# A change to a kernel

A Trainium2 kernel in raw Bass for eight cores. Each change is traced through the code before it is run; then its result is given, and at the end why.

## The inputs

From the reference program:

~~~python
D_MODEL = 1024
BATCH = 4
SEQ = 4096
DEPTH = 1
HGRN_HEADS = 4
HGRN_KEY_DIM = 128
HGRN_VAL_DIM = (D_MODEL // 2) // HGRN_HEADS
HGRN_KEY_WIDTH = HGRN_HEADS * HGRN_KEY_DIM
HGRN_WIDTH = HGRN_HEADS * HGRN_VAL_DIM
CHUNK = 64
POOL_WINDOWS = (2, 4, 8, 16)
POOL_GROUPS = len(POOL_WINDOWS)
POOL_WIDTH = D_MODEL - HGRN_WIDTH
POOL_GROUP_DIM = POOL_WIDTH // POOL_GROUPS
POOL_MAX_W = max(POOL_WINDOWS)
MIX_WIDTH = HGRN_WIDTH + POOL_WIDTH
IN_WIDTH = 2 * HGRN_KEY_WIDTH + 2 * HGRN_WIDTH + POOL_WIDTH
MEM_LEN = 256
XATTN_HEADS = 4
XATTN_HEAD_DIM = D_MODEL // XATTN_HEADS
D_FF = 4 * D_MODEL
EPS = 1e-6
def setup_inputs(seed: int = 0) -> dict:
    key = jax.random.key(seed)
    ks = jax.random.split(key, 24)
    f32 = jnp.float32
    def dense(k, shape, fan_in):
        return jax.random.normal(k, shape, f32) * (fan_in ** -0.5)
    def gain(k, shape):
        return 1.0 + 0.02 * jax.random.normal(k, shape, f32)
    return {
        "x": jax.random.normal(ks[0], (BATCH, SEQ, D_MODEL), f32),
        "mem": jax.random.normal(ks[1], (BATCH, MEM_LEN, D_MODEL), f32),
        "norm_mix_g": gain(ks[2], (DEPTH, D_MODEL)),
        "w_in": dense(ks[3], (DEPTH, D_MODEL, IN_WIDTH), D_MODEL),
        "lb_logits": 0.5 * jax.random.normal(ks[4], (DEPTH + 1, HGRN_KEY_WIDTH), f32),
        "hgrn_norm_g": gain(ks[5], (DEPTH, HGRN_HEADS, HGRN_VAL_DIM)),
        "w_pool": dense(ks[6], (DEPTH, POOL_GROUPS, POOL_GROUP_DIM, POOL_GROUP_DIM), POOL_GROUP_DIM),
        "pool_scale": gain(ks[7], (DEPTH, POOL_WIDTH)),
        "w_out": dense(ks[8], (DEPTH, MIX_WIDTH, D_MODEL), MIX_WIDTH),
        "norm_x_g": gain(ks[9], (DEPTH, D_MODEL)),
        "norm_mem_g": gain(ks[10], (DEPTH, D_MODEL)),
        "w_xq": dense(ks[11], (DEPTH, D_MODEL, XATTN_HEADS, XATTN_HEAD_DIM), D_MODEL),
        "w_xk": dense(ks[12], (DEPTH, D_MODEL, XATTN_HEADS, XATTN_HEAD_DIM), D_MODEL),
        "w_xv": dense(ks[13], (DEPTH, D_MODEL, XATTN_HEADS, XATTN_HEAD_DIM), D_MODEL),
        "w_xo": dense(ks[14], (DEPTH, XATTN_HEADS, XATTN_HEAD_DIM, D_MODEL), D_MODEL),
        "norm_ffn_g": gain(ks[15], (DEPTH, D_MODEL)),
        "w_ff1": dense(ks[16], (DEPTH, D_MODEL, D_FF), D_MODEL),
        "w_ff2": dense(ks[17], (DEPTH, D_FF, D_MODEL), D_FF),
        "final_norm_g": gain(ks[18], (D_MODEL,)),
    }
~~~

## The kernel

This version passes the check below. Parts that the changes do not touch are left out, as marked.

~~~python
import contextlib
import numpy as np
import concourse.bass as bass
import concourse.mybir as mybir
from concourse.bass_utils import run_bass_kernel_spmd
F32 = mybir.dt.float32
BF16 = mybir.dt.bfloat16
AF = mybir.ActivationFunctionType
ALU = mybir.AluOpType
AX = mybir.AxisListType
D = 1024
NTOK = 2048
# ... lines 13 to 15 left out
NORMS = (["P0", "P1", "P2", "P3", "M", "m0", "m1", "m2", "m3"] + [f"X{a}" for a in range(4)]
         + [f"F{a}" for a in range(4)] + [f"Z{a}" for a in range(4)])
NI = {n: i for i, n in enumerate(NORMS)}
GAIN = {"P": G_MIX, "M": G_MEM, "m": G_MIX, "X": G_X, "F": G_FFN, "Z": G_FIN}
XT = [1, 2, 3, 0]
MSLOT = {0: 1, 1: 2, 2: 0, 3: 1}
XSLOT = {0: 3, 1: 2, 2: 0, 3: 1}
IN_P, IN_F, IN_Q, IN_G, IN_V, OUT0 = 0, 1, 2, 3, 4, 5
# ... lines 24 to 27 left out
def build_program():
    nc = bass.Bass("TRN2", target_bir_lowering=False, dynamic_dma_scratch_size=4096)
    def din(name, shape):
        return nc.dram_tensor(name, list(shape), F32, kind="ExternalInput").ap()
    x_d = din("x", [4, 128, 8, 512])
    xp_d = din("xp", [4, 128, 8, 512])
# ... lines 34 to 36 left out
    w_xq_d = din("w_xq", [2, 128, 8, 512])
    w_xk_d = din("w_xk", [2, 128, 8, 512])
    w_xv_d = din("w_xv", [2, 128, 8, 512])
    w_xo_d = din("w_xo", [2, 128, 8, 512])
# ... lines 41 to 51 left out
    a_d = nc.dram_tensor("a_spill", [128, 8192], BF16, kind="Internal").ap()
    vo_d = nc.dram_tensor("vo_spill", [128, 8192], BF16, kind="Internal").ap()
    es = contextlib.ExitStack()
    with es:
        def sb(name, shape, dt):
            return es.enter_context(nc.sbuf_tensor("sb_" + name, list(shape), dt))
        def sem(name):
            return nc.alloc_semaphore(name=name)
        wreg = sb("wreg", [128, 7, 8, 512], BF16)
        xt = sb("xt", [128, 4, 8, 512], F32)
        scr = sb("scr", [128, 23168], F32)
        ident = sb("ident", [128, 128], BF16)
        ones = sb("ones", [128, 128], BF16)
# ... lines 65 to 70 left out
        psc = sb("psc", [128, 4], F32)
# ... lines 72 to 77 left out
        def view(off, nbytes, dtype=F32, pattern=None, **kw):
            ap = scr[:, int(off * 256):int(off * 256) + nbytes // 4]
            if dtype == BF16:
                ap = ap.bitcast(BF16)
            return ap if pattern is None else ap.rearrange(pattern, **kw)
        def xview(off, nbytes, dtype=F32, pattern=None, **kw):
            ap = xt[:, 3].rearrange("p k t -> p (k t)")[:, int(off * 256):int(off * 256) + nbytes // 4]
            if dtype == BF16:
                ap = ap.bitcast(BF16)
            return ap if pattern is None else ap.rearrange(pattern, **kw)
        hT = [view(8 * i, 8192, BF16, "p (k t) -> p k t", k=8) for i in range(2)]
# ... lines 89 to 96 left out
        th = view(60.5, 8192, F32, "p (h t) -> p h t", h=4)
# ... lines 98 to 100 left out
        sq = [view(80.5 + i, 1024, BF16) for i in range(2)]
        kd = view(82.5, 2048, BF16, "p (h t) -> p h t", h=2)
        kdT = view(84.5, 2048, BF16, "p (h n k) -> p h n k", h=2, n=4)
# ... lines 104 to 107 left out
        sT = xview(8, 2048, BF16, "p (h t) -> p h t", h=2)
        osq = xview(10, 2048, BF16, "p (h t) -> p h t", h=2)
        wps = xview(10, 1024, BF16, "p (g c) -> p g c", g=4)
        sbf = xview(12, 2048, BF16, "p (h n c) -> p h n c", h=2, n=4)
        wst = xview(14, 2048, F32, "p (g c) -> p g c", g=4)
        ones512 = view(57, 1024, BF16)
        Dp = [Db[:, 0], Db[:, 1], view(86.5, 2048), view(88.5, 2048)]
        memT = xview(0, 8192, F32, "p (k m) -> p k m", k=8)
# ... lines 116 to 132 stand in the diff
        pe_f = [view(48 + 4 * i, 4096, F32, "p (h m) -> p h m", h=4) for i in range(2)]
        pn = [view(56 + 2 * i, 2048, BF16, "p (h m) -> p h m", h=4) for i in range(2)]
        hf = [view(o, 8192, BF16, "p (k t) -> p k t", k=8) for o in (16, 24, 40, 68.5)]
        uT = hT
        rtmp = [view(76.5, 2048), view(78.5, 2048), view(82.5, 2048)]
        ffw = [wreg[:, i] for i in range(7)] + [unit(32), unit(48), unit(60.5)]
# ... lines 139 to 144 stand in the diff
        def spread(ap, n, w):
            return ap.rearrange("p (c o) -> p c o", o=1).to_broadcast([128, n, w])
        psum = es.enter_context(nc.psum_tensor("psum", [128, 8, 512], F32))
        bank = [psum[:, b, :] for b in range(8)]
        bank_bf = [psum[:, b, :].bitcast(BF16) for b in range(8)]
        NB = 7
        full = [sem(f"bank_full{b}") for b in range(8)]
        x_in = [[sem(f"x_in{s}_{c}") for c in range(4)] for s in range(4)]
        w_in = [sem(f"w_in{i}") for i in range(5)]
        wo_in = [sem(f"w_out_in{i}") for i in range(2)]
        kv_in = {n: [sem(f"{n}_in{i}") for i in range(2)] for n in ("xq", "xk", "xv", "xo")}
        ff_in = [sem(f"ff_in{i}") for i in range(16)]
        c_in = [sem(f"const_in{i}") for i in range(5)]
# ... lines 158 to 164 stand in the diff
        xs_out = [sem(f"x_spilled{c}") for c in range(4)]
        y_out = [sem(f"y_out{c}") for c in range(4)]
        s_set = sem("ones_set")
# ... lines 168 to 173 stand in the diff
        s_rs = sem("norm_rs")
        s_hT = sem("hT")
        s_th = sem("tanh_f")
        s_ln = sem("log_f")
        s_scan = sem("scan")
# ... lines 179 to 189 left out
        s_kd = sem("kd")
        s_kdT = sem("kdT")
        s_va = sem("v_act")
        s_vd = sem("v_dve")
        s_sT = sem("sT")
# ... lines 195 to 205 left out
        s_wps = sem("wps")
# ... lines 207 to 209 left out
        s_kva = sem("kv_act")
        s_kvd = sem("kv_dve")
# ... lines 212 to 220 left out
        def hT_n(n, kc=7):
            return 8 * NI[n] + kc + 1
# ... lines 223 to 249 left out
        def pe_prog(pe):
# ... lines 251 to 253 left out
            def take(key, name, *read):
                i = place.get(name, 0)
                place[name] = i + 1
                b = ring[name][i % len(ring[name])]
                for s, n in emptied[b]:
                    pe.wait_ge(s, n)
                emptied[b] = list(read)
                n_full[b] += 1
                fills[key] = (b, n_full[b])
                return b
            def need_hT(n, kc=7):
                pe.wait_ge(s_hT, hT_n(n, kc))
            def sums(n, kc):
                w = 256 if n == "M" else 512
                if kc == 0 and NI[n] > 0:
# ... lines 269 to 277 stand in the diff
                    ins = pe.matmul(bank[b], w[:, kc, c0:c0 + 128], src[:, kc, :], start=(kc == 0), stop=(kc == 7))
                ins.then_inc(full[b], 1)
            def in_w(u):
                pe.wait_ge(w_in[u], 16)
                return wreg[:, u]
            def f_proj(T, h, name):
                proj(("f", T, h), name, (s_th, 4 * T + h + 1), in_w(IN_F), 128 * h, hT[T % 2])
            def v_proj(T, n, name):
                w = in_w(IN_V)
                b = take(("v", T, n), name, ((s_vd if n % 2 else s_va), 2 * T + n // 2 + 1))
                for kc in range(8):
                    ins = pe.matmul(bank[b], hT[T % 2][:, kc, 128 * n:128 * n + 128], w[:, kc, :], start=(kc == 0),
                                    stop=(kc == 7))
                ins.then_inc(full[b], 1)
# ... lines 292 to 294 left out
            def kd_T(T, p, name):
                b = take(("kdT", T, p), name, (s_kdT, 2 * T + p + 1))
                if T < 4:
                    pe.wait_ge(s_ke, 2 * T + p + 1)
                else:
                    pe.wait_ge(s_kd, 2 * (T - 4) + p + 1)
# ... lines 301 to 307 stand in the diff
                pe.wait_ge(s_kdT, 2 * T + p + 1)
                b = take(("pf", T, p), "P", (s_stp, 4 * T + 2 * p + 2))
                for hh in range(2):
                    h = 2 * p + hh
                    for n in range(4):
                        ins = pe.matmul(bank[b][:, 128 * hh:128 * hh + 128], kdT[:, hh, n, :],
                                        vtok[:, n, 128 * h:128 * h + 128], start=(n == 0), stop=(n == 3))
                ins.then_inc(full[b], 1)
            pe.wait_ge(s_set, 1)
            for kc in range(8):
                sums("P0", kc)
            for i in range(3):
# ... lines 320 to 341 stand in the diff
                for kc in range(8):
                    ins = pe.matmul(bank[b][:, 16 * g:16 * g + 16], w[:, kc, 128 * g:128 * g + 128], hT[1][:, kc, 496:512],
                                    start=(kc == 0), stop=(kc == 7))
            ins.then_inc(full[b], 1)
            need_hT("M")
            def kv_proj(nm, w, place0):
                for jp in range(4):
                    if jp % 2 == 0:
                        pe.wait_ge(kv_in[nm][jp // 2], 16)
                    b = take((nm, jp), "P", ((s_kvd if jp % 2 else s_kva), place0 + jp // 2 + 1))
                    for jj in range(2):
                        j4 = (2 * jp + jj) % 4
                        for kc in range(8):
# ... lines 355 to 392 stand in the diff
                bb = [take(("p", m, g), "G", (s_pb, 4 * m + g + 1)) for g in range(3)]
                for kc in range(8):
                    need_hT(f"m{m}", kc)
                    for g in range(3):
                        ins = pe.matmul(bank[bb[g]], w[:, kc, 128 * g:128 * g + 128], src[:, kc, :], start=(kc == 0),
                                        stop=(kc == 7))
                        if kc == 7:
                            ins.then_inc(full[bb[g]], 1)
                proj(("p", m, 3), "G", (s_pb, 4 * m + 4), w, 384, src)
            def scores(m, h, name):
# ... lines 403 to 406 left out
                for n in range(4):
                    lo = 128 * n
# ... lines 409 to 422 left out
            def chain(m, p):
# ... lines 424 to 427 left out
                for n in range(4):
                    lo = 128 * n
# ... lines 430 to 453 left out
            def out_proj(m, dc, name):
# ... lines 455 to 459 left out
                for kc in (4, 5, 6, 7, 0, 1, 2, 3):
                    if kc >= 4:
                        pe.wait_ge(s_pw, pw[m, kc - 4, "pooled"])
                        src = pooled[m % 2][:, kc - 4, :]
                    else:
                        pe.wait_ge(s_mix, 4 * m + kc + 1)
                        src = mixL[:, kc, :]
                    ins = pe.matmul(bank[b], w[:, kc, c0:c0 + 128], src, start=(kc == 4), stop=(kc == 3))
                ins.then_inc(full[b], 1)
            def body(i):
# ... lines 470 to 472 left out
                nxt = f"m{i + 1}" if i < 3 else "X0"
# ... lines 474 to 514 left out
                sums(nxt, 7)
                if back:
                    o_sums(m, 1)
                for n in range(4):
# ... lines 519 to 524 stand in the diff
            p_proj(0)
            for i in range(4):
                body(i)
            def att_scores(a, n, name):
# ... lines 529 to 531 left out
                for hp in range(2):
# ... lines 533 to 536 left out
                    ins.then_inc(full[b], 1)
            def att_T(a, n, name):
                k = 4 * a + n
                b = take(("T", a, n), name, (s_pt, k + 1))
                for j in range(8):
                    h, mc = divmod(j, 2)
# ... lines 543 to 597 left out
            for a in range(4):
                nxt = ("X2", "X3", "F0", "F1")[a]
# ... lines 600 to 633 left out
        def act_prog(a):
            def wait_full(key):
                b, n = fills[key]
                a.wait_ge(full[b], n)
                return b
            def rs(n):
                w = 256 if n == "M" else 512
                i = NI[n]
                acc = bank[NB][:, 0:w]
                a.wait_ge(s_sum, 8 * i + 8)
                a.activation(out=acc, in_=acc, func=AF.Ln, scale=1.0 / D, bias=EPS).then_inc(s_nln, 1)
                a.wait_ge(s_nln, i + 1)
                a.activation(out=acc, in_=acc, func=AF.Exp, scale=-0.5).then_inc(s_rs, 1)
# ... lines 647 to 651 left out
            def ln_f(T, p):
                for h in (2 * p, 2 * p + 1):
# ... lines 654 to 657 left out
                    else:
                        a.wait_ge(s_scan, 4 * 4)
                        if 4 * (T - 4) + h >= 2:
                            a.wait_ge(s_qe, 4 * (T - 4) + h - 1)
                    a.activation(out=Lb[:, h % 2, :], in_=th[:, h, :], func=AF.Ln, scale=lsc[h], bias=lbi[h]).then_inc(s_ln, 1)
            def copy_v(T, n):
# ... lines 664 to 668 left out
                a.copy(vtok[:, n, :], bank[b]).then_inc(s_va, 1)
            def kdT_copy(T, p):
                b = wait_full(("kdT", T, p))
                if 2 * T + p > 0:
# ... lines 673 to 686 stand in the diff
                ln_f(T, 1)
                if T:
                    kdT_copy(T - 1, 1)
                for p in range(2):
                    a.wait_ge(s_ext, 2 * T + p + 1)
                    for h in (2 * p, 2 * p + 1):
                        ins = a.activation(out=Dp[h], in_=Dp[h], func=AF.Exp, scale=-1.0, bias=pv[:, h:h + 1])
                    ins.then_inc(s_ed, 1)
                    if T:
                        a.wait_ge(s_stp, 4 * (T - 1) + 2 * p + 2)
# ... lines 697 to 702 stand in the diff
                return ap[:, 2 * jp:2 * jp + 2, :].rearrange("p j m -> p (j m)")
            for jp in (0, 2):
# ... lines 705 to 734 stand in the diff
                    h = 2 * p + hh
                    if n > 0:
                        a.wait_ge(s_st, st_n(m, h, n - 1))
                    elif m > 0:
# ... lines 739 to 741 left out
                    if n == 0 and (m or p):
                        pm, pp = (m, 0) if p else (m - 1, 1)
                        wait_full(("ob", pm, 2 * pp + hh))
                    a.copy(sbf[:, hh, n, :], Sst[:, n % 2, h, :]).then_inc(s_sbf, 1)
# ... lines 746 to 761 left out
            def exps(i, p):
# ... lines 763 to 767 left out
                a.activation(out=Df, in_=Lf, func=AF.Exp, scale=-1.0).then_inc(s_ed, 1)
# ... lines 769 to 774 left out
            def silu_g(i, h):
# ... lines 776 to 783 stand in the diff
                m = i - 1
                back = i > 0
                T = 4 + i
                nxt = f"m{i + 1}" if i < 3 else "X0"
# ... lines 788 to 824 left out
                    o_rms(m)
# ... lines 826 to 833 stand in the diff
                a.wait_ge(s_mx, k + 1)
# ... lines 835 to 841 left out
            def att_norm(at, n):
# ... lines 843 to 847 left out
                for h in range(4):
                    a.activation(out=pn[r][:, h, :], in_=pe_f[r][:, h, :], func=AF.Copy,
                                 scale=stat[:, r, 8 + h:9 + h]).then_inc(s_pn, 1)
# ... lines 851 to 924 left out
        def dve_prog(v):
            def wait_full(key):
                b, n = fills[key]
                v.wait_ge(full[b], n)
                return b
            def norm(n, src, dst, kcs=range(8)):
                w = 256 if n == "M" else 512
                v.wait_ge(s_rs, NI[n] + 1)
                for kc in kcs:
                    v.scalar_tensor_tensor(dst[:, kc, :], src[:, kc, :], gcol(n, kc), bank[NB][:, 0:w], ALU.mult,
                                           ALU.mult).then_inc(s_hT, 1)
            def copy_v(T, n):
                b = wait_full(("v", T, n))
                if T and T <= 4:
                    wait_full(("pf", T - 1, 1))
# ... lines 940 to 946 stand in the diff
            v.tensor_scalar(small[:, 4:8], small[:, 0:4], -0.25, -0.25, ALU.mult, ALU.add).then_inc(s_sm, 1)
            v.tensor_scalar(small[:, 8:12], small[:, 0:4], 0.25, 0.25, ALU.mult, ALU.add).then_inc(s_sm, 1)
            v.tensor_scalar(small[:, 12:16], small[:, 0:4], -0.25, 0.75, ALU.mult, ALU.add).then_inc(s_sm, 1)
            norm("P0", xt[:, 0], hT[0])
            v.wait_ge(s_sm, 4)
            v.wait_ge(s_set, 3)
            for T in range(4):
# ... lines 954 to 970 left out
                def steps(q):
                    for h in range(4):
# ... lines 973 to 976 left out
                        v.scalar_tensor_tensor(Sst[:, 1 - q % 2, h, :], Sst[:, q % 2, h, :], pv[:, 4 + h:5 + h],
                                               bank[b][:, 128 * (h % 2):128 * (h % 2) + 128], ALU.mult, ALU.add).then_inc(s_stp, 1)
                if T:
                    steps(T - 1)
                copy_v(T, 1)
# ... lines 982 to 1009 stand in the diff
                    wait_full(("ob", m, h - 2))
                elif m:
                    wait_full(("ob", m - 1, h + 2))
                v.tensor_tensor(sT[:, h % 2, :].rearrange("p (n t) -> p n t", n=4),
                                bank[b].rearrange("p (n t) -> p n t", n=4),
                                mask[:].rearrange("p (o t) -> p o t", o=1).to_broadcast([128, 4, 128]),
                                ALU.mult).then_inc(s_sT, 1)
            def states(m, p):
                v.wait_ge(s_exs, 2 * (4 + m) + p + 1)
                for n in range(4):
                    for h in (2 * p, 2 * p + 1):
# ... lines 1021 to 1030 left out
                        v.scalar_tensor_tensor(Sst[:, 1 - n % 2, h, :], Sst[:, n % 2, h, :], hv[:, p, c:c + 1],
                                               bank[b][:, 128 * n:128 * n + 128], ALU.mult, ALU.add).then_inc(s_st, 1)
# ... lines 1033 to 1038 stand in the diff
                    v.wait_ge(s_osq, 4 * m + h + 1)
                    v.scalar_tensor_tensor(og[h], bank[b], gno[:, h:h + 1], gate[:, h, :], ALU.mult,
                                           ALU.mult).then_inc(s_og, 1)
            def mix(m):
# ... lines 1043 to 1045 left out
                for h in range(4):
                    b, _ = fills["os", m, h]
                    v.wait_ge(s_og, 4 * m + h + 1)
                    v.tensor_tensor(mixL[:, h, :], og[h], bank[b], ALU.mult).then_inc(s_mix, 1)
# ... lines 1050 to 1062 left out
            def extract(i, p):
                v.wait_ge(s_scan, 4 * (4 + i) + 2 * p + 2)
# ... lines 1065 to 1073 left out
            def sub(i, p):
                v.tensor_tensor(L3, D3, D3[:, :, 31:32].to_broadcast([128, 16, 64]), ALU.subtract).then_inc(s_sub, 1)
# ... lines 1076 to 1083 stand in the diff
                v.scalar_tensor_tensor(ke[:, 2 * p:2 * p + 2, :], th[:, 2 * p:2 * p + 2, :], -1.0, Db, ALU.add,
                                       ALU.mult).then_inc(s_ke, 1)
            def mult_q2(i, p):
# ... lines 1087 to 1089 left out
                v.tensor_tensor(q2[:, 2 * p:2 * p + 2, :].rearrange("p h (n j) -> p (h n) j", n=8),
                                qe[:, 2 * p:2 * p + 2, :].rearrange("p h (n j) -> p (h n) j", n=8),
                                spread(e[:, 0:16], 16, 64), ALU.mult).then_inc(s_q2, 1)
# ... lines 1093 to 1101 left out
            for i in range(4):
# ... lines 1103 to 1119 left out
                nxt = f"m{i + 1}" if i < 3 else "X0"
                src = xt[:, MSLOT[i + 1]] if i < 3 else xt[:, XSLOT[XT[0]]]
# ... lines 1122 to 1130 left out
                norm(nxt, src, hT[(i + 1) % 2], range(4, 8))
                if back:
                    mix(m)
                scan(i, 0)
# ... lines 1135 to 1140 stand in the diff
                mult_qe(i, 1)
                mult_ke(i, 0)
# ... lines 1143 to 1154 stand in the diff
                mult_qe(i, 3)
                mult_ke(i, 1)
# ... lines 1157 to 1162 stand in the diff
                wait_full(("S", a, n, 0))
                wait_full(("S", a, n, 1))
# ... lines 1165 to 1256 left out
        def pool_prog(p):
            def wait_full(key):
                b, n = fills[key]
# ... lines 1260 to 1271 stand in the diff
                        p.wait_ge(x_in[slot][kc // 2], 16 * nth)
                return ready
            def load_in(u):
                p.dma_start(out=wreg[:, u], in_=w_in_d[u]).then_inc(w_in[u], 16)
            def load_ff(i):
# ... lines 1277 to 1310 stand in the diff
                    step[0] += 1
                    ins.then_inc(s_pw, 1)
# ... lines 1313 to 1319 stand in the diff
                if m >= 2:
                    wait_full(("out", m - 2, 7))
                for g in range(4):
                    p.wait_ge(s_pb, 4 * m + g + 1)
                    p.wait_ge(s_pw, pw[m, g, "head"])
                    now, sh = pbuf[g], 1
                    for i in range(g + 1):
                        to, lo = ptmp[i % 2], 2 * sh - 1
                        p.wait_ge(s_pw, step[0])
                        done(p.tensor_tensor(to[:, lo:528], now[:, lo:528], now[:, lo - sh:528 - sh], ALU.add))
                        now, sh = to, 2 * sh
                    p.wait_ge(s_pw, pw[m, g, "sum"])
                    if m == 0:
                        p.wait_ge(c_in[4], 16)
                        done(p.tensor_tensor(now[:, 16:32], now[:, 16:32], icnt[:, g, :], ALU.mult))
                        done(p.tensor_scalar(now[:, 32:528], now[:, 32:528], 1.0 / POOL_W[g], 0.0, ALU.mult, ALU.add))
                    else:
                        done(p.tensor_scalar(now[:, 16:528], now[:, 16:528], 1.0 / POOL_W[g], 0.0, ALU.mult, ALU.add))
                    p.wait_ge(s_pw, pw[m, g, "mean"])
                    done(p.tensor_tensor(pooled[m % 2][:, g, :], now[:, 16:528], pbuf[g][:, 16:528], ALU.subtract))
                    done(p.tensor_copy(halo[:, g, :], pbuf[g][:, 512:528]))
            def kd_of(m, pr):
                p.wait_ge(s_ke, 2 * (4 + m) + pr + 1)
                p.wait_ge(s_exs, 2 * (4 + m) + pr + 1)
                T, pp = (4 + m, 0) if pr else (3 + m, 1)
                wait_full(("kdT", T, pp))
                p.tensor_tensor(kd.rearrange("p h (n j) -> p (h n) j", n=8),
                                ke[:, 2 * pr:2 * pr + 2, :].rearrange("p h (n j) -> p (h n) j", n=8),
                                spread(hv[:, pr, 16:32], 16, 64), ALU.mult).then_inc(s_kd, 1)
# ... lines 1349 to 1361 left out
            for i in range(4):
                if i:
                    kd_of(i - 1, 1)
                if i < 3:
# ... lines 1366 to 1377 stand in the diff
            squares("X1", xa(1), after_resid(1))
            squares("X2", xa(2), after_resid(2))
# ... lines 1380 to 1417 left out
        def sp_prog(s):
            def wait_full(key):
                b, n = fills[key]
                s.wait_ge(full[b], n)
# ... lines 1422 to 1430 stand in the diff
            s.wait_ge(w_in[IN_F], 16)
            load_x(xp_d, 1, 1)
            load_x(xp_d, 2, 2)
            s.wait_ge(s_hT, hT_n("P0"))
            load_x(xp_d, 3, 0)
            s.dma_start(out=memT, in_=mem_d).then_inc(m_in, 16)
            s.wait_ge(s_hT, hT_n("P1"))
# ... lines 1438 to 1450 stand in the diff
                s.dma_start(out=xs_d[:, 2 * c:2 * c + 2, :], in_=xt[:, MSLOT[0], 2 * c:2 * c + 2, :]).then_inc(xs_out[c], 16)
            for c in range(4):
# ... lines 1453 to 1460 stand in the diff
                s.dma_start(out=xt[:, 3, 2 * c:2 * c + 2, :], in_=xs_d[:, 2 * c:2 * c + 2, :]).then_inc(x_in[3][c], 16)
            for a in range(4):
                for c in range(4):
                    s.wait_ge(s_hT, hT_n(f"Z{a}", 2 * c + 1))
                    s.dma_start(out=y_d[XT[a]][:, 2 * c:2 * c + 2, :],
                                in_=xt[:, XSLOT[XT[a]], 2 * c:2 * c + 2, :]).then_inc(y_out[c], 16)
# ... lines 1467 to 1486 left out
def _constants():
    ident = np.eye(128, dtype=np.float32)
# ... lines 1489 to 1494 left out
def kernel(x, mem, norm_mix_g, w_in, lb_logits, hgrn_norm_g, w_pool, pool_scale, w_out,
# ... lines 1496 to 1529 left out
    for core in range(8):
        b, half = divmod(core, 2)
# ... lines 1532 to 1540 left out
    for core in range(8):
        b, half = divmod(core, 2)
# ... lines 1543 to 1545 left out
~~~

## The check

Each version is built for the chip and then run in the instruction-level simulator with its race detector on. The run must end, and the outputs must be finite and agree with the reference within bounds. A version can fail by a data race, a semaphore race, a deadlock, NaN or inf, wrong values, a read of memory that it has not written, or a refusal by the build. The simulator fills memory that was never written with NaN and refuses most reads of bytes that still belong to an earlier tile.

## Change 1, to the kernel above

~~~diff
--- before.py
+++ after.py
@@ -116,17 +116,19 @@
         hm = xview(8, 4096, BF16, "p (k m) -> p k m", k=8)
         kT = xview(12, 4096, BF16, "p (j m) -> p j m", j=8)
         vT = xview(0, 4096, BF16, "p (j m) -> p j m", j=8)
+        sqp = [view(32 + i, 1024, BF16) for i in range(8)]
+        kdp = [kd, view(40, 2048, BF16, "p (h t) -> p h t", h=2)]
         def unit(off):
             return view(off, 8192, BF16, "p (k c) -> p k c", k=8)
+        x0_flat = xt[:, 0].rearrange("p k t -> p (k t)").bitcast(BF16)
         xk_w = [wreg[:, 5], wreg[:, 6]]
         xv_w = [unit(16), unit(24)]
-        xq_w = [unit(32), unit(40)]
-        xo_w = [unit(48), wreg[:, IN_G]]
-        A0 = wreg[:, 5:7].rearrange("p u k c -> p (u k c)")
-        VO0 = view(16, 16384, BF16)
+        xq_w = [x0_flat[:, 4096 * i:4096 * i + 4096].rearrange("p (k c) -> p k c", k=8) for i in range(2)]
+        xo_w = [wreg[:, 5], wreg[:, 6]]
+        Ast = [xview(4 + 4 * i, 4096, BF16, "p (d c) -> p d c", d=2) for i in range(2)]
+        VO0 = x0_flat
         A1 = wreg[:, 0:2].rearrange("p u k c -> p (u k c)").rearrange("p (d c) -> p d c", d=8)
         VO1 = wreg[:, 2:4].rearrange("p u k c -> p (u k c)").rearrange("p (j c) -> p j c", j=8)
-        A0v = A0.rearrange("p (d c) -> p d c", d=8)
         VO0v = VO0.rearrange("p (j c) -> p j c", j=8)
         hq = hT
         PT = [view(60.5, 8192, BF16, "p (j t) -> p j t", j=8), view(32, 8192, BF16, "p (j t) -> p j t", j=8)]
@@ -139,6 +141,10 @@
         cq = [small[:, 4 + h:5 + h] for h in range(4)]
         lsc = [small[:, 8 + h:9 + h] for h in range(4)]
         lbi = [small[:, 12 + h:13 + h] for h in range(4)]
+        def sq_at(n, kc):
+            return sqp[kc] if NI[n] <= NI["m0"] else sq[kc % 2]
+        def sq_n(n, kc):
+            return 8 * NI[n] - 4 + kc + 1 if NI[n] else kc // 2 + 1
         def gcol(n, kc):
             c = 8 * GAIN[n[0]] + kc
             return gains[:, c:c + 1]
@@ -158,7 +164,7 @@
         cb_in = [sem(f"cst_in{i}") for i in range(3)]
         m_in = sem("mem_in")
         wp_in = sem("w_pool_in")
-        a_out = sem("a_spilled")
+        a_out = [sem(f"a_spilled{i}") for i in range(2)]
         vo_out = sem("vo_spilled")
         a_in = sem("a_back")
         vo_in = sem("vo_back")
@@ -168,6 +174,7 @@
         s_sm = sem("small_dve")
         s_sma = sem("small_act")
         s_sq = sem("sq_pool")
+        s_sq0 = sem("sq_first")
         s_sqz = sem("sq_act")
         s_sum = sem("norm_sum")
         s_nln = sem("norm_ln")
@@ -269,9 +276,11 @@
                     pe.wait_ge(s_hT, 8 * NI[n])
                 if n[0] == "Z":
                     pe.wait_ge(s_sqz, 8 * int(n[1]) + kc + 1)
+                elif n == "P0" and kc % 2:
+                    pe.wait_ge(s_sq0, kc // 2 + 1)
                 else:
-                    pe.wait_ge(s_sq, 8 * NI[n] + kc + 1)
-                pe.matmul(bank[NB][:, 0:w], ones[:], sq[kc % 2][:, 0:w], start=(kc == 0), stop=(kc == 7)).then_inc(s_sum, 1)
+                    pe.wait_ge(s_sq, sq_n(n, kc))
+                pe.matmul(bank[NB][:, 0:w], ones[:], sq_at(n, kc)[:, 0:w], start=(kc == 0), stop=(kc == 7)).then_inc(s_sum, 1)
             def proj(key, name, read, w, c0, src):
                 b = take(key, name, read)
                 for kc in range(8):
@@ -301,7 +310,7 @@
                 for hh in range(2):
                     for n in range(4):
                         lo = 512 * hh + 128 * n
-                        ins = pe.transpose(bank_bf[b][:, lo:lo + 128], kd[:, hh, 128 * n:128 * n + 128], ident[:])
+                        ins = pe.transpose(bank_bf[b][:, lo:lo + 128], (kdp[p] if T < 4 else kd)[:, hh, 128 * n:128 * n + 128], ident[:])
                 ins.then_inc(full[b], 1)
             def prefix_states(T, p):
                 need_v(T)
@@ -320,22 +329,23 @@
                 pe.wait_ge(cb_in[i], 16)
             for T in range(4):
                 need_hT(f"P{T}")
-                nxt = f"P{T + 1}" if T < 3 else "M"
                 for h in range(4):
                     f_proj(T, h, "P")
-                    sums(nxt, 2 * h)
-                    sums(nxt, 2 * h + 1)
+                    if T < 2:
+                        sums(f"P{T + 1}", 2 * h)
+                        sums(f"P{T + 1}", 2 * h + 1)
                 if T:
                     kd_T(T - 1, 0, "P")
-                v_proj(T, 0, "P")
-                v_proj(T, 1, "P")
-                if T:
-                    kd_T(T - 1, 1, "P")
-                    prefix_states(T - 1, 0)
-                v_proj(T, 2, "P")
-                if T:
-                    prefix_states(T - 1, 1)
-                v_proj(T, 3, "P")
+                for n in range(4):
+                    v_proj(T, n, "P")
+                    if T in (1, 2):
+                        sums(("P3", "M")[T - 1], 2 * n)
+                        sums(("P3", "M")[T - 1], 2 * n + 1)
+                    if T and n == 1:
+                        kd_T(T - 1, 1, "P")
+                        prefix_states(T - 1, 0)
+                    if T and n == 2:
+                        prefix_states(T - 1, 1)
             w = in_w(IN_P)
             b = take(("halo",), "P", (s_halo, 1))
             for g in range(4):
@@ -355,38 +365,39 @@
                             ins = pe.matmul(bank[b][:, 256 * jj:256 * jj + 256], w[jp // 2][:, kc, 128 * j4:128 * j4 + 128],
                                             hm[:, kc, :], start=(kc == 0), stop=(kc == 7))
                     ins.then_inc(full[b], 1)
+                    if nm == "xk":
+                        sums("m0", 2 * jp)
+                        sums("m0", 2 * jp + 1)
             kv_proj("xk", xk_w, 0)
             kd_T(3, 0, "P")
             kv_proj("xv", xv_w, 2)
             kd_T(3, 1, "P")
             prefix_states(3, 0)
             prefix_states(3, 1)
-            pe.wait_ge(s_kva, 2)
-            pe.wait_ge(s_kvd, 2)
-            for dc in range(8):
-                if dc % 4 == 0:
-                    pe.wait_ge(kv_in["xq"][dc // 4], 16)
-                for hp in range(2):
-                    b = take(("A", dc, hp), "P", ((s_kvd if hp else s_kva), 4 + dc + 1))
-                    for hh in range(2):
+            def fold_attention():
+                pe.wait_ge(s_kva, 4)
+                pe.wait_ge(s_kvd, 4)
+                for dc in range(8):
+                    if dc % 4 == 0:
+                        pe.wait_ge(kv_in["xq"][dc // 4], 16)
+                    for hp in range(2):
+                        b = take(("A", dc, hp), "P", ((s_kvd if hp else s_kva), 4 + dc + 1))
+                        for hh in range(2):
+                            for e in range(2):
+                                j = 4 * hp + 2 * hh + e
+                                ins = pe.matmul(bank[b][:, 256 * hh:256 * hh + 256],
+                                                xq_w[dc // 4][:, j, 128 * (dc % 4):128 * (dc % 4) + 128], kT[:, j, :],
+                                                start=(e == 0), stop=(e == 1))
+                        ins.then_inc(full[b], 1)
+                for half in range(2):
+                    pe.wait_ge(kv_in["xo"][half], 16)
+                    for i in range(8):
+                        h, mc = divmod(i, 2)
+                        b = take(("VO", half, i), "P", ((s_kvd if i % 2 else s_kva), 12 + 4 * half + i // 2 + 1))
                         for e in range(2):
-                            j = 4 * hp + 2 * hh + e
-                            ins = pe.matmul(bank[b][:, 256 * hh:256 * hh + 256],
-                                            xq_w[dc // 4][:, j, 128 * (dc % 4):128 * (dc % 4) + 128], kT[:, j, :],
+                            ins = pe.matmul(bank[b], vT[:, 2 * h + e, 128 * mc:128 * mc + 128], xo_w[half][:, 2 * h + e, :],
                                             start=(e == 0), stop=(e == 1))
-                    ins.then_inc(full[b], 1)
-                sums("m0", dc)
-            pe.wait_ge(s_kva, 4)
-            pe.wait_ge(s_kvd, 4)
-            for k, half in enumerate((1, 0)):
-                pe.wait_ge(kv_in["xo"][half], 16)
-                for i in range(8):
-                    h, mc = divmod(i, 2)
-                    b = take(("VO", half, i), "P", ((s_kvd if i % 2 else s_kva), 12 + 4 * k + i // 2 + 1))
-                    for e in range(2):
-                        ins = pe.matmul(bank[b], vT[:, 2 * h + e, 128 * mc:128 * mc + 128], xo_w[half][:, 2 * h + e, :],
-                                        start=(e == 0), stop=(e == 1))
-                    ins.then_inc(full[b], 1)
+                        ins.then_inc(full[b], 1)
             def p_proj(m):
                 w = in_w(IN_P)
                 src = hT[m % 2]
@@ -519,6 +530,8 @@
                     v_proj(T, n, "G")
                 if i < 3:
                     p_proj(i + 1)
+                if i == 0:
+                    fold_attention()
                 if back:
                     for dc in range(8):
                         out_proj(m, dc, "OUT")
@@ -673,14 +686,18 @@
                     pT, pp = (T, 0) if p else (T - 1, 1)
                     wait_full(("pf", pT, pp) if pT < 4 else ("st", pT - 4, 2 * pp + 1))
                 a.copy(kdT.rearrange("p h n k -> p (h n k)"), bank_bf[b]).then_inc(s_kdT, 1)
+            for kc in range(1, 8, 2):
+                a.wait_ge(x_in[0][kc // 2], 16)
+                a.activation(out=sq_at("P0", kc), in_=xt[:, 0, kc, :], func=AF.Square).then_inc(s_sq0, 1)
+            rs("P0")
             a.wait_ge(s_sm, 1)
             a.activation(out=small[:, 0:4], in_=small[:, 16:20], func=AF.Tanh, scale=0.5).then_inc(s_sma, 1)
-            rs("P0")
             a.wait_ge(s_sm, 4)
             for T in range(4):
                 for h in range(4):
                     tanh_f(T, h)
-                rs(f"P{T + 1}" if T < 3 else "M")
+                if T < 2:
+                    rs(f"P{T + 1}")
                 ln_f(T, 0)
                 if T:
                     kdT_copy(T - 1, 0)
@@ -697,6 +714,8 @@
                     a.activation(out=pv[:, 4 + 2 * p:6 + 2 * p], in_=pv[:, 2 * p:2 * p + 2], func=AF.Exp).then_inc(s_exs, 1)
                 copy_v(T, 0)
                 copy_v(T, 2)
+                if T in (1, 2):
+                    rs(("P3", "M")[T - 1])
             b = wait_full(("halo",))
             a.copy(halo[:].rearrange("p g t -> p (g t)"), bank[b][:, 0:64]).then_inc(s_halo, 1)
             def flat(ap, jp):
@@ -705,30 +724,33 @@
                 b = wait_full(("xk", jp))
                 a.copy(flat(kT, jp), bank[b]).then_inc(s_kva, 1)
             kdT_copy(3, 0)
+            rs("m0")
             for jp in (0, 2):
                 b = wait_full(("xv", jp))
                 a.copy(flat(vT, jp), bank[b]).then_inc(s_kva, 1)
             kdT_copy(3, 1)
-            for dc in range(8):
-                b = wait_full(("A", dc, 0))
-                a.activation(out=A0v[:, dc, 0:512], in_=bank[b], func=AF.Copy, scale=1.0 / 16).then_inc(s_kva, 1)
-            rs("m0")
-            for half in (1, 0):
-                for i in range(0, 8, 2):
-                    b = wait_full(("VO", half, i))
-                    a.copy(VO0v[:, i, 512 * half:512 * half + 512], bank[b]).then_inc(s_kva, 1)
-            a.wait_ge(wp_in, 16)
-            a.wait_ge(c_in[3], 16)
-            wait_full(("A", 7, 1))
-            for g in range(4):
-                a.activation(out=wps[:, g, :], in_=wst[:, g, :], func=AF.Copy, scale=psc[:, g:g + 1]).then_inc(s_wps, 1)
+            def copy_A(dcs):
+                for dc in dcs:
+                    b = wait_full(("A", dc, 0))
+                    if dc >= 4:
+                        a.wait_ge(a_out[dc // 2 % 2], 16)
+                    a.activation(out=Ast[dc // 2 % 2][:, dc % 2, 0:512], in_=bank[b], func=AF.Copy,
+                                 scale=1.0 / 16).then_inc(s_kva, 1)
+            def copy_VO():
+                for half in range(2):
+                    for i in range(0, 8, 2):
+                        b = wait_full(("VO", half, i))
+                        wait_full(("A", 7, 1))
+                        a.copy(VO0v[:, i, 512 * half:512 * half + 512], bank[b]).then_inc(s_kva, 1)
+                a.wait_ge(wp_in, 16)
+                a.wait_ge(c_in[3], 16)
+                for g in range(4):
+                    a.activation(out=wps[:, g, :], in_=wst[:, g, :], func=AF.Copy, scale=psc[:, g:g + 1]).then_inc(s_wps, 1)
             def copy_p(m):
                 for g in range(4):
                     b = wait_full(("p", m, g))
                     if m:
                         a.wait_ge(s_pw, pw[m - 1, g, "halo"])
-                    else:
-                        wait_full(("VO", 0, 7))
                     a.copy(pbuf[g][:, 16:528], bank[b]).then_inc(s_pb, 1)
             def states_bf(m, p, n):
                 for hh in range(2):
@@ -776,8 +798,6 @@
                 b = wait_full(("g", i, h))
                 if i:
                     a.wait_ge(s_og, 4 * (i - 1) + h + 1)
-                else:
-                    a.wait_ge(vo_out, 16)
                 a.activation(out=gate[:, h, :], in_=bank[b], func=AF.Silu).then_inc(s_g, 1)
             copy_p(0)
             for i in range(4):
@@ -826,8 +846,14 @@
                 if i < 3:
                     copy_p(i + 1)
                 exps(i, 0)
+                if i == 0:
+                    copy_A(range(4))
                 ln_f(T, 1)
+                if i == 0:
+                    copy_A(range(4, 8))
                 exps(i, 1)
+                if i == 0:
+                    copy_VO()
             def att_exp(at, n):
                 k = 4 * at + n
                 r = k % 2
@@ -940,7 +966,7 @@
                 elif T:
                     wait_full(("ob", T - 5, 3))
                 v.tensor_copy(vtok[:, n, :], bank[b]).then_inc(s_vd, 1)
-            for i in range(5):
+            for i in range(2):
                 v.wait_ge(c_in[i], 16)
             v.tensor_tensor(small[:, 16:20], lbl[:, 4:8], lbl[:, 0:4], ALU.subtract).then_inc(s_sm, 1)
             v.wait_ge(s_sma, 1)
@@ -982,28 +1008,36 @@
                 copy_v(T, 3)
                 for p in range(2):
                     if 2 * T + p > 0:
-                        wait_full(("kdT", T, 0) if p else ("kdT", T - 1, 1))
+                        if T:
+                            wait_full(("kdT", T - 1, p))
                     v.wait_ge(s_ed, 2 * T + p + 1)
                     for h in (2 * p, 2 * p + 1):
-                        ins = v.scalar_tensor_tensor(kd[:, h % 2, :], th[:, h, :], -1.0, Dp[h], ALU.add, ALU.mult)
+                        ins = v.scalar_tensor_tensor(kdp[p][:, h % 2, :], th[:, h, :], -1.0, Dp[h], ALU.add, ALU.mult)
                     ins.then_inc(s_ke, 1)
             def flat(ap, jp):
                 return ap[:, 2 * jp:2 * jp + 2, :].rearrange("p j m -> p (j m)")
             for jp in (1, 3):
                 b = wait_full(("xk", jp))
                 v.tensor_copy(flat(kT, jp), bank[b]).then_inc(s_kvd, 1)
+            norm("m0", xt[:, MSLOT[0]], hT[0], range(4))
             for jp in (1, 3):
                 b = wait_full(("xv", jp))
                 v.tensor_copy(flat(vT, jp), bank[b]).then_inc(s_kvd, 1)
+                if jp == 1:
+                    norm("m0", xt[:, MSLOT[0]], hT[0], range(4, 8))
             steps(3)
-            for dc in range(8):
-                b = wait_full(("A", dc, 1))
-                v.tensor_scalar(A0v[:, dc, 512:1024], bank[b], 1.0 / 16, 0.0, ALU.mult, ALU.add).then_inc(s_kvd, 1)
-            norm("m0", xt[:, MSLOT[0]], hT[0])
-            for half in (1, 0):
-                for i in range(1, 8, 2):
-                    b = wait_full(("VO", half, i))
-                    v.tensor_copy(VO0v[:, i, 512 * half:512 * half + 512], bank[b]).then_inc(s_kvd, 1)
+            def copy_A(dcs):
+                for dc in dcs:
+                    b = wait_full(("A", dc, 1))
+                    if dc >= 4:
+                        v.wait_ge(a_out[dc // 2 % 2], 16)
+                    v.tensor_scalar(Ast[dc // 2 % 2][:, dc % 2, 512:1024], bank[b], 1.0 / 16, 0.0, ALU.mult,
+                                    ALU.add).then_inc(s_kvd, 1)
+            def copy_VO():
+                for half in range(2):
+                    for i in range(1, 8, 2):
+                        b = wait_full(("VO", half, i))
+                        v.tensor_copy(VO0v[:, i, 512 * half:512 * half + 512], bank[b]).then_inc(s_kvd, 1)
             def mask_scores(m, h):
                 b = wait_full(("sc", m, h))
                 if h >= 2:
@@ -1033,6 +1067,7 @@
             def o_gate(m, p):
                 for h in (2 * p, 2 * p + 1):
                     b = wait_full(("ob", m, h))
+                    v.wait_ge(c_in[2], 16)
                     v.wait_ge(s_g, 4 * m + h + 1)
                     if h < 2:
                         v.wait_ge(s_ke, 2 * (4 + m) + 2)
@@ -1076,8 +1111,6 @@
             def mult_qe(i, h):
                 v.wait_ge(s_ec, 2 * i + h // 2 + 1)
                 v.wait_ge(s_q, 4 * i + h + 1)
-                if i == 0:
-                    v.wait_ge(vo_out, 16)
                 v.scalar_tensor_tensor(qe[:, h, :], qs[:, h, :], cq[h], Lb[:, h % 2, :], ALU.mult, ALU.mult).then_inc(s_qe, 1)
             def mult_ke(i, p):
                 v.wait_ge(s_ed, 2 * (4 + i) + p + 1)
@@ -1135,6 +1168,8 @@
                 scan(i, 1)
                 extract(i, 0)
                 sub(i, 0)
+                if i == 0:
+                    copy_A((0, 1))
                 r(0)
                 r(1)
                 mult_qe(i, 0)
@@ -1143,12 +1178,16 @@
                 r(2)
                 mult_q2(i, 0)
                 mult_x(i, 0)
+                if i == 0:
+                    copy_A((2, 3, 4, 5))
                 r(3)
                 scan(i, 2)
                 scan(i, 3)
                 r(4)
                 extract(i, 1)
                 sub(i, 1)
+                if i == 0:
+                    copy_A((6, 7))
                 r(5)
                 r(6)
                 mult_qe(i, 2)
@@ -1157,6 +1196,8 @@
                 r(7)
                 mult_q2(i, 1)
                 mult_x(i, 1)
+                if i == 0:
+                    copy_VO()
             def att_max(a, n):
                 k = 4 * a + n
                 b, _ = fills["S", a, n, 0]
@@ -1260,12 +1301,15 @@
                 p.wait_ge(full[b], n)
             def squares(n, src, ready):
                 w = 256 if n == "M" else 512
-                for kc in range(8):
+                for kc in range(0, 8, 1 if NI[n] else 2):
                     ready(kc)
                     i = 8 * NI[n] + kc
-                    if i >= 2:
-                        p.wait_ge(s_sum, i - 1)
-                    p.tensor_tensor(sq[kc % 2][:, 0:w], src[:, kc, :], src[:, kc, :], ALU.mult).then_inc(s_sq, 1)
+                    if NI[n] > NI["m0"]:
+                        if n != "m1" or kc >= 2:
+                            p.wait_ge(s_sum, i - 1)
+                    elif NI[n]:
+                        p.wait_ge(s_sum, i - 7)
+                    p.tensor_tensor(sq_at(n, kc)[:, 0:w], src[:, kc, :], src[:, kc, :], ALU.mult).then_inc(s_sq, 1)
             def loaded(slot, nth):
                 def ready(kc):
                     if kc % 2 == 0:
@@ -1277,34 +1321,35 @@
                 kind, q, half, to = FFW[i]
                 src = w_ff1_d if kind == "1" else w_ff2_d
                 p.dma_start(out=ffw[to], in_=src[2 * q + half]).then_inc(ff_in[i], 16)
-            load_in(IN_F)
+            def load_kv(nm, w, src):
+                for half in range(2):
+                    p.dma_start(out=w[half], in_=src[half]).then_inc(kv_in[nm][half], 16)
+            def mem_ready(kc):
+                p.wait_ge(m_in, 16)
             p.memset(ones[:], 1.0).then_inc(s_set, 1)
             p.memset(ones512, 1.0).then_inc(s_set, 1)
             p.memset(Sst[:], 0.0).then_inc(s_set, 1)
+            p.wait_ge(x_in[0][1], 16)
+            load_in(IN_F)
             p.dma_start(out=ident[:], in_=cst_d[:, 0:128]).then_inc(cb_in[0], 16)
             p.dma_start(out=mask[:], in_=cst_d[:, 128:256]).then_inc(cb_in[1], 16)
             p.dma_start(out=smask[:], in_=cst_d[:, 256:768]).then_inc(cb_in[2], 16)
             squares("P0", xt[:, 0], loaded(0, 1))
             load_in(IN_V)
             squares("P1", xt[:, 1], loaded(1, 1))
+            squares("P2", xt[:, 2], loaded(2, 1))
+            load_kv("xk", xk_w, w_xk_d)
+            squares("P3", xt[:, 0], loaded(0, 2))
+            load_kv("xv", xv_w, w_xv_d)
             load_in(IN_P)
-            for half in range(2):
-                p.dma_start(out=xk_w[half], in_=w_xk_d[half]).then_inc(kv_in["xk"][half], 16)
-            squares("P2", xt[:, 2], loaded(2, 1))
-            for half in range(2):
-                p.dma_start(out=xv_w[half], in_=w_xv_d[half]).then_inc(kv_in["xv"][half], 16)
-            squares("P3", xt[:, 0], loaded(0, 2))
-            def mem_ready(kc):
-                p.wait_ge(m_in, 16)
-            for half in range(2):
-                p.dma_start(out=xq_w[half], in_=w_xq_d[half]).then_inc(kv_in["xq"][half], 16)
             squares("M", memT, mem_ready)
-            for half in (1, 0):
-                p.dma_start(out=xo_w[half], in_=w_xo_d[half]).then_inc(kv_in["xo"][half], 16)
             load_in(IN_Q)
+            load_in(IN_G)
             squares("m0", xt[:, MSLOT[0]], loaded(MSLOT[0], 2))
-            wait_full(("VO", 1, 7))
-            load_in(IN_G)
+            p.wait_ge(s_hT, hT_n("P3"))
+            load_kv("xq", xq_w, w_xq_d)
+            wait_full(("xk", 3))
+            load_kv("xo", xo_w, w_xo_d)
             step = [0]
             def windows(m):
                 def done(ins):
@@ -1313,7 +1358,7 @@
                 for g in range(4):
                     if m == 0:
                         p.wait_ge(s_halo, 1)
-                        wait_full(("VO", 0, 7))
+                        p.wait_ge(s_scan, 16)
                     else:
                         p.wait_ge(s_pw, pw[m - 1, g, "halo"])
                     done(p.tensor_copy(pbuf[g][:, 0:16], halo[:, g, :]))
@@ -1366,12 +1411,12 @@
                     squares(f"m{i + 1}", xt[:, MSLOT[i + 1]], loaded(MSLOT[i + 1], (2, 3, 3)[i]))
                 else:
                     squares("X0", xa(0), after_resid(0))
+                windows(i)
+                kd_of(i, 0)
                 if i == 0:
-                    p.wait_ge(a_out, 16)
+                    wait_full(("VO", 1, 7))
                     for half in range(2):
                         p.dma_start(out=wreg[:, OUT0 + half], in_=w_out_d[half]).then_inc(wo_in[half], 16)
-                windows(i)
-                kd_of(i, 0)
             wait_full(("v", 7, 3))
             load_ff(0)
             kd_of(3, 1)
@@ -1422,9 +1467,9 @@
             def load_x(src, tile, slot):
                 for c in range(4):
                     s.dma_start(out=xt[:, slot, 2 * c:2 * c + 2, :], in_=src[tile][:, 2 * c:2 * c + 2, :]).then_inc(x_in[slot][c], 16)
-            load_x(xp_d, 0, 0)
             s.dma_start(out=gains[:], in_=gains_d[:, :]).then_inc(c_in[0], 16)
             s.dma_start(out=lbl[:], in_=lbl_d[:, :]).then_inc(c_in[1], 16)
+            load_x(xp_d, 0, 0)
             s.dma_start(out=gno[:], in_=gno_d[:, :]).then_inc(c_in[2], 16)
             s.dma_start(out=psc[:], in_=psc_d[:, :]).then_inc(c_in[3], 16)
             s.dma_start(out=icnt[:].rearrange("p g t -> p (g t)"), in_=icnt_d[:, :]).then_inc(c_in[4], 16)
@@ -1438,13 +1483,15 @@
             load_x(x_d, 0, MSLOT[0])
             s.wait_ge(s_hT, hT_n("P2"))
             load_x(x_d, 1, MSLOT[1])
-            s.wait_ge(s_kva, 12)
-            s.wait_ge(s_kvd, 12)
-            s.dma_start(out=a_d, in_=A0).then_inc(a_out, 16)
+            for i in range(4):
+                s.wait_ge(s_kva, 4 + 2 * i + 2)
+                s.wait_ge(s_kvd, 4 + 2 * i + 2)
+                s.dma_start(out=a_d[:, 2048 * i:2048 * i + 2048], in_=Ast[i % 2].rearrange("p d c -> p (d c)")).then_inc(a_out[i % 2], 16)
             s.dma_start(out=wst.rearrange("p g c -> p (g c)"), in_=w_pool_d).then_inc(wp_in, 16)
             s.wait_ge(s_kva, 20)
             s.wait_ge(s_kvd, 20)
             s.dma_start(out=vo_d, in_=VO0).then_inc(vo_out, 16)
+            s.wait_ge(vo_out, 16)
             load_x(x_d, 2, MSLOT[2])
             for c in range(4):
                 s.wait_ge(s_res, res_out(0, 2 * c + 1))
@@ -1453,8 +1500,11 @@
                 s.wait_ge(xs_out[c], 16)
                 s.dma_start(out=xt[:, MSLOT[3], 2 * c:2 * c + 2, :], in_=x_d[3][:, 2 * c:2 * c + 2, :]).then_inc(x_in[MSLOT[3]][c], 16)
             wait_full(("f", 7, 3))
+            s.wait_ge(a_out[0], 32)
+            s.wait_ge(a_out[1], 32)
             s.dma_start(out=wreg[:, 0:2].rearrange("p u k c -> p (u k c)"), in_=a_d).then_inc(a_in, 16)
             wait_full(("g", 3, 3))
+            s.wait_ge(vo_out, 16)
             s.dma_start(out=wreg[:, 2:4].rearrange("p u k c -> p (u k c)"), in_=vo_d).then_inc(vo_in, 16)
             wait_full(("out", 3, 7))
             for c in range(4):
~~~

### Trace

1. Hunks in order.
   - Views: `sqp` at 32-40 KiB, `kdp[1]` at 40-42, `xq_w` and `VO0` in x slot 0, `xo_w` in wreg 5 and 6, `Ast[0]` at xview 4-8, `Ast[1]` at xview 8-12.
   - `sq_at`, `sq_n`; semaphores `a_out[2]` and `s_sq0`.
   - PE: `sums` waits, `kd_T` source, P3/M sums under `v_proj`, m0 sums under xk, `fold_attention` moved into body 0.
   - ACT: odd P0 squares, `rs` moves, `copy_A`, `copy_VO`, wps, dropped VO and vo_out waits.
   - DVE: fewer constant waits, `kdp`, early m0 norm, `copy_A`, `copy_VO`, gno wait in `o_gate`.
   - Pool: squares counts, load order, windows wait, later w_out load.
   - SP: four A spills, vo_out and a_out waits.

2. Are the square counts right? Pool does P0 at kc 0, 2, 4, 6, so s_sq reaches 4. `sq_n` gives 1..4 for even P0 and 8*1-4+0+1 = 5 for P1 kc 0, up to 44 for m0 kc 7. Odd P0 waits s_sq0 1..4, and ACT posts four. Reuse of `sqp[kc]` waits `s_sum >= i - 7`: P1 kc 0 needs 1, m0 kc 7 needs 40. m1 returns to `sq`: kc 0 and 1 need no release from the new sums, and kc 2 waits 49. These close.

3. Does the single norm bank stay ordered? PE runs P1 in T=0, P2 then P3 in T=1, M in T=2, m0 in xk. Each kc 0 waits `8 * NI[n]` on s_hT: P3 waits 24 and m0 waits 40. ACT calls `rs` in the same order. The DVE norms inside the T loop are left out, so their exact place is not seen. The printed m0 norm follows the xk waits, so PE has finished P2 in hT[0].

4. Is kdp safe? Trip T=0 writes both halves with no older reader. T=1 waits kdT(0,0) and kdT(0,1) for p=0 and p=1; T=3 waits kdT(2,p). `kd_T(3,1)` reads `kdp[1]`, and Pool's first `kd_of(0,0)` waits kdT(3,1). Closed.

5. Slot 0 reuse: xq is loaded after `hT_n("P3")`, when norm P3 has read the slot. Pool made the P3 squares, and norm P3 comes after their sums, so the same wait covers them. VO0 overwrites xq after A(7,1): ACT says `wait_full(("A", 7, 1))`, and DVE has drained that bank. SP waits `vo_out` 16 before loading x tile 2 there, and squares m2 asks for the third load. xo overwrites xk after `wait_full(("xk", 3))`; w_out follows VO(1,7). Closed.

6. Could body 0 deadlock? ACT does exps(0,0), A 0-3, ln_f(4,1), A 4-7, exps(0,1), VO. DVE does A 0,1 after `sub(i, 0)`, A 2-5 after mult_x(0,0), A 6,7 after sub(0,1). ln_f needs s_qe 1 and 2, and mult_qe(0,0) and (0,1) precede DVE's A 2-5. dc 4 waits a_out[0] 16, whose spill needs kva = kvd = 6, that is dc 0 and 1. dc 6 waits a_out[1] 16, needing 8, that is dc 2 and 3. Windows(0), behind squares m1 in Pool's queue, waits for `s_halo` 1, copy_p(0), `c_in[4]` and old scans; its halo lets copy_p(1) run. No cycle appears in the printed lines.

7. Copy counts: xk and xv give 4, A gives 12, VO gives 20. The spills wait 6, 8, 10, 12, and VO readers use 12 + 4*half + i//2 + 1. They agree. Increments on `a_out[0]` cannot mix: spill 2 needs dc 4, which waited for spill 0. The same holds for spills 1 and 3.

8. Region checks at the fold. Ast[1] replaces hm after PE's xv products. Ast[0] replaces memT after norm M. vT is at 0-4 and kT at 12-16. wst at 14-16 lands after kva = kvd = 12, when kT has been read. These close.

9. Who frees Ast after the last spills? Spill i=3 reads `Ast[1]`, xview 8-12, and raises a_out[1] to 32. The wait for 32 stands only in SP: `s.wait_ge(a_out[1], 32)`, after f(7,3). wps is xview 10-11, inside Ast[1]. ACT writes it after `a.wait_ge(wp_in, 16)` and `a.wait_ge(c_in[3], 16)`. Its last a_out wait was 16, for spill 1. Does VO progress imply spill 3? kva 20 comes from VO copies, which wait on PE and not on the DMA. The `vo_out` wait is for another DMA, and ACT does not take it before wps. ACT therefore has no wait for spill 3's own completion.

10. Does wp_in order it through the queue? The wst load is issued by SP right after spill 3. The Trainium skill's DMA page says that completion is not FIFO per issuing engine, and that the completion semaphore is the ordering a kernel author has. It also says that, within one queue of one SDMA engine, a later descriptor's completion means an earlier one has finished reading. If both transfers take 16 engines, that protects this read on the chip; the `w_pool_d` shape is left out. A detector that takes a DMA as complete only through its own semaphore would not take that edge. The code elsewhere waits explicitly for such pairs on this queue: `s.wait_ge(xs_out[c], 16)` before the reload, `s.wait_ge(vo_out, 16)` before tile 2.

11. The same gap recurs: `sT` at 8-10 and `osq` at 10-12 are written in body 1 with no printed a_out wait at 32. The spill's DRAM side does close: a_in waits both counts at 32.

12. Remaining places: `copy_p(0)` loses its VO wait because xo left 48-56. Windows gains `s_scan` 16, which covers old scan reads of ones512. The gate and qe waits on vo_out go because VO0 left 16-32. gno, psc and icnt are each waited for before first use. No other fault shows.

13. Counts, slot reuse and the fold's interleaving hold. The weak place is the wps write over the last A spill's source, ordered by no wait for that spill's own completion and only by queue read order. If the detector demands a semaphore edge, a data race at wps comes first; if it honours queue order, the version passes. The forecast leans narrowly to the race.

Verdict before the run: it fails with a data race (chance of passing: 46 in 100).

### Result

The version failed with a data race.

~~~text
RaceCondition: Single-core race (core 0)
WRITE(sb_xt) without proper synchronization with prior op READ(sb_xt) that updates a_spilled1 to 32, but this WRITE only waited on a_spilled1 >= 16. The prior op is SDMA packets on HWDGE queue of SP (qSPDynamicHW) engines 0,1,2,3,4,5,6,7,8,9,10,11,12,13,14,15 (#33 on engine 0).
Prior Instruction I-12260 :  SP DMACopy out=[dt.bfloat16@a_spill_set+6144:[[8192, 128], [1, 2048]]] in=[dt.bfloat16@sb_xt_set+28672:[[32768, 128], [1, 2048]]] queue=qSPDynamicHW mode=Copy oob_is_err=True cce_op=AluOpType.bypass single_packet=False ant_dge_precooked=True  update:S[a_spilled1]+=16
Current Instruction I-9991 : DVE TensorTensor out=[dt.bfloat16@sb_xt_set+28672:[[32768, 128], [1, 512]]] in=[dt.float32@psum_set+512:[[4096, 128], [1, 512]], dt.bfloat16@sb_mask_set:[[128, 128], [0, 4], [1, 128]]] op=AluOpType.mult  update:S[sT]++1
~~~

## Trying a fix

Step 11: I-9991 is DVE's `sT` write, I-12260 spill 3 from `Ast[1]`; DVE waited `a_out[1]` 16, not 32. Steps 9 and 11 name `wps` and `osq` too. ACT and DVE each need 32 on both counts after their last `Ast` copies, before reusing those bytes.

~~~diff
--- before.py
+++ after.py
@@ -743,4 +743,6 @@
                         wait_full(("A", 7, 1))
                         a.copy(VO0v[:, i, 512 * half:512 * half + 512], bank[b]).then_inc(s_kva, 1)
+                a.wait_ge(a_out[0], 32)
+                a.wait_ge(a_out[1], 32)
                 a.wait_ge(wp_in, 16)
                 a.wait_ge(c_in[3], 16)
@@ -1039,4 +1041,6 @@
                         b = wait_full(("VO", half, i))
                         v.tensor_copy(VO0v[:, i, 512 * half:512 * half + 512], bank[b]).then_inc(s_kvd, 1)
+                v.wait_ge(a_out[0], 32)
+                v.wait_ge(a_out[1], 32)
             def mask_scores(m, h):
                 b = wait_full(("sc", m, h))
~~~

Both engines now take the completion of spills 2 and 3 before body 1 writes `sT`, and before `wps`. The spills need counts of 10 and 12, which both engines post before VO, so no cycle forms; each semaphore ends at 32. The run stopped at its first report, so a reuse in left-out lines, such as a Pool write or the regions the fold vacated, may still show. That keeps some doubt. Chance of passing: 82 in 100.

The patched version passed the check.

The run confirms that the reported pair is ordered and that nothing else fails in the check; it was not run on a chip. The patch cures the fault, and its waits stand after the VO copies, so the spills may still run beside them. The cause's "32 on both counts" is wider than the printed lines show: `sT`, `osq` and `wps` lie in `Ast[1]`, so the `a_out[0]` waits, like ACT's for `osq`, rest on left-out lines. No hunk was tested alone.

## Why change 1 failed

The rule is in the message (only `>= 16` was waited on) and in the Trainium skill's DMA page: the full completion count is the ordering a kernel author has. The version before kept `A0` in `wreg[:, 5:7]`, so no spill read xview 8 to 12.

On a chip, whether the spill would always have finished reading before this write is not shown, so harm is unclear (not run).

The trace in hindsight. The forecast was right. Steps 9 and 11 decided it: the missing wait for 32, found first at `wps`, then at `sT`.

Step 13 names the wrong place in "a data race at wps comes first": the reported writer is the DVE `TensorTensor` into `sT`, which step 11 ranked as a recurrence.

Step 10's doubt, whether `wp_in` orders the `wps` write through the queue, stays open: no `wps` pair is named, and the patched version waits for 32 before `wps` as well. Read-before-write order holds within one ring and not across engines, and the `w_pool_d` shape is left out. Step 13's "if it honours queue order, the version passes" does not follow, because it leaves `sT` out: no printed line makes DVE wait for `wp_in` before it.

Step 12 rests on left-out lines (the places of `pbuf`, `gate` and `qe`), and step 3 on the place of the norms.

To carry over. When a staging buffer for spill DMAs is put over bytes that other views use, check that every later write is ordered after the last spill's read, as by a wait for its full count on the writer's engine or on one that the write follows. The count that freed the slot for its reuse is not enough.
